# A change to a kernel

A Trainium2 kernel in raw Bass. Each change is traced through the code before it is run; then its result is given, and at the end why.

## The inputs

From the reference program:

~~~python
D_MODEL = 1024
BATCH = 1
SEQ = 512
DEPTH = 1
CHUNK = 64
MIX_WIDTH = D_MODEL
A_HEADS = 8
A_KV_HEADS = 2
A_HEAD_DIM = 64
A_WIDTH = A_HEADS * A_HEAD_DIM
WINDOW = 128
WINDOW_CHUNKS = max(1, round(WINDOW / CHUNK))
B_HEADS = 4
B_KEY_DIM = 128
B_VAL_DIM = 128
B_WIDTH = B_HEADS * B_VAL_DIM
ROPE_BASE = 10000.0
GN_EPS = 1e-5
REL_BUCKETS = 32
REL_MAX_DIST = 128
N_GROUPS = 4
EXPERTS_PER_GROUP = 4
N_EXPERTS = N_GROUPS * EXPERTS_PER_GROUP
TOP_K_IN_GROUP = 2
D_EXPERT = 512
RMS_EPS = 1e-6
IN_SPLITS = [A_WIDTH, A_KV_HEADS * A_HEAD_DIM, A_KV_HEADS * A_HEAD_DIM,
             B_HEADS * B_KEY_DIM, B_HEADS * B_KEY_DIM, B_WIDTH, B_WIDTH]
IN_COLS = sum(IN_SPLITS)
kernel_name = "hymba_swa_sink_retention_hier_moe"
_drawn_inputs = setup_inputs
def setup_inputs(seed: int = 0) -> dict:
    key = jax.random.key(seed)
    ks = jax.random.split(key, 17)
    f = jnp.float32
    nrm = lambda k, shape, s: jax.random.normal(k, shape, f) * s
    return {
        "x": nrm(ks[0], (BATCH, SEQ, D_MODEL), 1.0),
        "norm1_g": 1.0 + nrm(ks[1], (DEPTH, D_MODEL), 0.01),
        "w_in": nrm(ks[2], (DEPTH, D_MODEL, IN_COLS), D_MODEL ** -0.5),
        "attn_sinks": nrm(ks[3], (DEPTH, A_HEADS), 0.5),
        "rel_bias": nrm(ks[4], (REL_BUCKETS, A_HEADS), 0.5),
        "ret_gn_g": 1.0 + nrm(ks[5], (DEPTH, B_WIDTH), 0.01),
        "w_out": nrm(ks[6], (DEPTH, MIX_WIDTH, D_MODEL), MIX_WIDTH ** -0.5),
        "norm2_g": 1.0 + nrm(ks[7], (DEPTH, D_MODEL), 0.01),
        "router_group_w": nrm(ks[8], (DEPTH, D_MODEL, N_GROUPS), D_MODEL ** -0.5),
        "router_group_b": nrm(ks[9], (DEPTH, N_GROUPS), 0.01),
        "router_expert_w": nrm(ks[10], (DEPTH, D_MODEL, N_EXPERTS), D_MODEL ** -0.5),
        "router_expert_b": nrm(ks[11], (DEPTH, N_EXPERTS), 0.01),
        "w_gate": nrm(ks[12], (DEPTH, N_EXPERTS, D_MODEL, D_EXPERT), D_MODEL ** -0.5),
        "w_up": nrm(ks[13], (DEPTH, N_EXPERTS, D_MODEL, D_EXPERT), D_MODEL ** -0.5),
        "w_down": nrm(ks[14], (DEPTH, N_EXPERTS, D_EXPERT, D_MODEL), D_EXPERT ** -0.5),
        "final_norm_g": 1.0 + nrm(ks[15], (D_MODEL,), 0.01),
    }
def setup_inputs(seed=0):
    import zlib
    import numpy as np
    out = dict(_drawn_inputs(seed))
    spreads = {}
    factors = {'norm1_g': 3.044,
     'attn_sinks': 64.0,
     'ret_gn_g': 5.344,
     'norm2_g': 4.455,
     'router_group_b': 36.768,
     'router_expert_b': 16.765,
     'final_norm_g': 32.846}
    for name, (base, spread) in spreads.items():
        noise = np.random.default_rng([zlib.crc32(name.encode()), seed]).standard_normal(out[name].shape)
        drawn = base * np.exp(spread * noise) if base else spread * noise
        out[name] = __import__('jax').numpy.asarray(drawn.astype(out[name].dtype))
    for name, factor in factors.items():
        out[name] = (out[name] * factor).astype(out[name].dtype)
    return out
~~~

## The kernel

This version passes the check below. Parts that the changes do not touch are left out, as marked.

~~~python
from contextlib import ExitStack
import math
import numpy as np
import concourse.bass as bass
from concourse import mybir
P = 128
ALU = mybir.AluOpType
ACT = mybir.ActivationFunctionType
F32 = mybir.dt.float32
F32R = mybir.dt.float32r
I32 = mybir.dt.int32
BF16 = mybir.dt.bfloat16
AX_X = mybir.AxisListType.X
D = 1024
S = 512
T = S // P
KD = D // P
CHUNK = 64
A_HEADS, A_DIM = 8, 64
B_HEADS, B_DIM = 4, 128
N_GROUPS, PER_GROUP = 4, 4
E = N_GROUPS * PER_GROUP
F = 512
KF = F // P
N_LOGITS = N_GROUPS + E
# ... lines 26 to 29 left out
WIN = 3 * CHUNK
GRAN = 2048
SEG = 512
NA, NB, NO = 3, 8, 4
N1 = NA + NB + NO
# ... lines 35 to 37 left out
UNITS = (S // P - 1) * E
QUARTER = P // 4
START_FILL = (2, 4, 6, 2, 12)
NO_ROW = 4096
C_IDENT, C_ORDER, C_SLOT, C_DESC, C_KEEP = 0, 128, 256, 320, 340
# ... lines 43 to 45 left out
O_BIAS, O_DECAY, O_ROT = 19456, 20992, 22016
O_P, O_PT = 22528, 23552
# ... lines 48 to 58 left out
RET_SCORE_SLOTS = (18, 20, 27, 29)
MASK_SLOTS = (18, 20, 27, 31)
# ... lines 61 to 68 stand in the diff
    return math.log(1.0 - 2.0 ** (-5.0 - h))
def split_value(g):
    return 4 * (g + 1) if g < N1 + 2 else 4 * (N1 + 2) + (g - N1 - 1)
# ... lines 72 to 77 left out
def build(nc, x, norm1_g, w_in, attn_sinks, rel_bias, ret_gn_g, w_out, norm2_g, rg_w, rg_b, re_w, re_b,
          w_gate, w_up, w_down, final_g, table, out):
    ctx = ExitStack()
    with ctx:
# ... lines 82 to 87 left out
        def sem(name):
            return ctx.enter_context(nc.semaphore(name))
# ... lines 90 to 99 left out
        stat, _ = sb("stat", 48)
        norm_tmp, _ = sb("norm_tmp", 36)
        rbias, _ = sb("rbias", N_LOGITS)
# ... lines 103 to 105 left out
        meta, _ = sb("meta", E * 4, I32)
        count_w, _ = sb("count_w", P)
        over, _ = sb("over", 2 * UNITS + 1, I32)
# ... lines 109 to 114 left out
        ps = ctx.enter_context(nc.psum_tensor("ps", [P, 8, 512], F32))
        def region(o, n):
            return arena[:, o:o + n]
        ident = keep[:, C_IDENT:C_IDENT + P]
        order = keep[:, C_ORDER:C_ORDER + P]
# ... lines 120 to 128 left out
        bias = region(O_BIAS, A_HEADS * WIN).rearrange("p (h j) -> p h j", h=A_HEADS)
# ... lines 130 to 138 left out
        bucket = region(O_SCM, REL_LEN)
        rel_w = region(O_SCM + REL_LEN, 8)
        rel_tab = region(O_SCM + REL_LEN + 8, REL_LEN)
        h_buf = [region(O_P, D), region(O_PT, D)]
# ... lines 143 to 155 stand in the diff
        ht_lo = act_lo[:, :].rearrange("p (k s) -> p k s", k=KD)
        xt = [(act_hi[:, b * D:(b + 1) * D].rearrange("p (k s) -> p k s", k=KD),
               act_lo[:, b * D:(b + 1) * D].rearrange("p (k s) -> p k s", k=KD)) for b in range(2)]
        hid_t = (act_hi[:, 2 * D:2 * D + F].rearrange("p (k s) -> p k s", k=KF),
                 act_lo[:, 2 * D:2 * D + F].rearrange("p (k s) -> p k s", k=KF))
        rw_v = rw[:, :].rearrange("p (k n) -> p k n", k=KD)
        meta_v = meta[:, :].rearrange("p (e f) -> p e f", f=4)
        upper_b, ones_b = count_w[:, 0:P // 2].bitcast(BF16), count_w[:, P // 2:P].bitcast(BF16)
        meta_rec = meta_out[:, :].rearrange("p (t k f) -> p t k f", t=T, k=2)
        sum_sq, rms, eps = stat[:, 0:12], stat[:, 12:24], stat[:, 44:46]
        neg_max, sink_d, p_sum, denom, r_denom = (stat[:, 24 + 4 * i:28 + 4 * i] for i in range(5))
        route = y_buf[0][:, 0:640]
        pair_any = route[:, 488:528].bitcast(BF16)
        at_rank = act_lo[:, 2560:3584].rearrange("p (c r) -> p c r", c=2 * T)
        records = act_lo[:, 3584:4096].rearrange("p (c e f) -> p c e f", c=2 * T, f=4)
# ... lines 171 to 175 left out
        h2_dram = dram("h2_dram", (S, D), F32)
# ... lines 177 to 182 left out
        w_gate_v = w_gate.rearrange("a e (k p) n -> (a e) p k n", p=P)
        w_up_v = w_up.rearrange("a e (k p) n -> (a e) p k n", p=P)
# ... lines 185 to 190 stand in the diff
        w2_in = [sem(f"w2_in{s}") for s in range(RING2)]
        hi_done, lo_done, mm_done = sem("hi_done"), sem("lo_done"), sem("mm_done")
        sq_done, root_done, h_ready, h_turned, h_hi, h_lo = (sem(n) for n in ("sq_done", "root_done", "h_ready", "h_turned", "h_hi", "h_lo"))
        qkv_copied = sem("qkv_copied")
        dve_step, act_step = sem("dve_step"), sem("act_step")
        rel_mm, rel_copied, rel_out, skew_out = sem("rel_mm"), sem("rel_copied"), sem("rel_out"), sem("skew_out")
        s_ready, logit_ready, exp_done, p_turned, pt_copied, o_ready, mix_a = (
            sem(n) for n in ("s_ready", "logit_ready", "exp_done", "p_turned", "pt_copied", "o_ready", "mix_a"))
        sink_exp = sem("sink_exp")
        rot_ready, rot_turned, rot_copied = sem("rot_ready"), sem("rot_turned"), sem("rot_copied")
        v_copied, silu_done, g_ready = sem("v_copied"), sem("silu_done"), sem("g_ready")
# ... lines 202 to 219 stand in the diff
        info_ready, y_scaled = sem("info_ready"), sem("y_scaled")
        y_in = [sem(f"y_in{t}") for t in range(T)]
        o_final, out_sent = sem("o_final"), sem("out_sent")
        zero_set, y_zeroed, y_added, res_added, inv_done = (
            sem(n) for n in ("zero_set", "y_zeroed", "y_added", "res_added", "inv_done"))
        tokens_set, pick_ready, placed = sem("tokens_set"), sem("pick_ready"), sem("placed")
        idx_ready, x3_ready, pool_passed = sem("idx_ready"), sem("x3_ready"), sem("pool_passed")
# ... lines 227 to 232 left out
        def long_lists(eng, unit, first=None, after=None, otherwise=None):
            eng.wait_ge(over_set, 1)
            total = eng.value_load(over[0:1, 2 * UNITS:2 * UNITS + 1], min_val=0, max_val=UNITS)
# ... lines 236 to 274 left out
        def _(sp):
# ... lines 276 to 280 left out
            def load1(g):
# ... lines 282 to 290 left out
                elif g < NA + NB:
                    pair, part, half = (g - NA) // 4, (g - NA) // 2 % 2, (g - NA) % 2
# ... lines 293 to 298 left out
                else:
                    half, cols = (g - NA - NB) % 2, (g - NA - NB) // 2
# ... lines 301 to 314 left out
            for n in range(RING2):
                kind, e = ("g", 0) if n < 2 else (kind_of(n), expert_shift(n))
                if n < RING1:
                    sp.wait_ge(lo_done, split_value(N1 - RING1 + (n - N1) % RING1))
# ... lines 319 to 325 stand in the diff
            with sp.Fori(1, E // 2 - 1) as q:
                for s in range(RING2):
                    sp.wait_ge(lo_done, q * RING2 + (split_value(N1 + s + RING2) - 2 * RING2))
# ... lines 329 to 358 left out
        def _(pool):
# ... lines 360 to 378 left out
            pool.dma_start(bias, bass.AP(skew_dram.tensor, REL_ZERO - CHUNK,
                                         [[A_HEADS * REL_LEN - 1, P], [REL_LEN, A_HEADS], [1, WIN]])
                           ).then_inc(bias_in, 16)
            pool.dma_start(rbias[:, 0:N_GROUPS], bass.AP(rg_b.tensor, 0, [[0, P], [1, N_GROUPS]])).then_inc(rbias_in, 16)
# ... lines 383 to 388 stand in the diff
            pool.wait_ge(m_turned, 2 * T)
            pool.dma_start(gain2, bass.AP(norm2_g.tensor, 0, [[0, P], [1, D]])).then_inc(gain_in, 16)
            for t in range(T):
# ... lines 392 to 405 stand in the diff
                    with pool.If(more > 2):
                        move(P)
                    with pool.Else():
                        move(3 * QUARTER)
                with pool.Else():
                    with pool.If(more > 0):
                        move(2 * QUARTER)
                    with pool.Else():
# ... lines 414 to 420 stand in the diff
                    bounds_check=last_token, oob_is_err=False).then_inc(rows_in[b], 16))
# ... lines 422 to 427 left out
            def traffic(b, e, gather_next, reuse, last=False):
                if gather_next:
                    pool.wait_ge(x_turned, e * 2 + 4)
                    pool.wait_ge(rows_in[1 - b], e * 8 + (16 + 8 * b))
# ... lines 432 to 434 left out
                nc.gpsimd.tensor_copy(row_info[:, 4 * b:4 * b + 3], meta[:, bass.ds(e * 4, 3)]).then_inc(info_ready, 1)
# ... lines 436 to 443 stand in the diff
            for t in range(T):
                for k in range(2):
                    pool.indirect_dma_start(
                        meta_dram, bass.IndirectOffsetOnAxis(ap=slot_idx[:, 2 * t + k:2 * t + k + 1], axis=0),
                        meta_rec[:, t, k, :], None).then_inc(meta_sent, 16)
# ... lines 449 to 459 left out
            def traffic_unit(r, e, c):
# ... lines 461 to 464 left out
                pool.indirect_dma_start(x_rows[0], None, h2_dram, bass.IndirectOffsetOnAxis(ap=ov_row[:, 0:1], axis=0),
                                        bounds_check=last_token, oob_is_err=False).then_inc(ov_rows, 16)
# ... lines 467 to 479 left out
        def _(act):
            def split_piece(g, piece):
                if piece == 0:
                    if g < N1:
                        act.wait_ge(w1_in[slot1(g)], w1_value(g))
                    else:
                        act.wait_ge(w2_in[g - N1], 16)
                    if g >= SPLIT:
                        act.wait_ge(mm_done, used_value(g - SPLIT))
                src, dst, _ = piece_views(g, piece)
                nc.scalar.activation(dst, src, ACT.Copy).then_inc(hi_done, 1)
# ... lines 491 to 501 stand in the diff
            load_root_table()
# ... lines 503 to 516 left out
            def softmax_exp(u):
                w0 = P if u < 2 else CHUNK
                act.wait_ge(logit_ready, u + 1)
                for hh in range(4):
                    nc.scalar.activation(prob[:, hh, w0:], prob[:, hh, w0:], ACT.Exp, bias=neg_max[:, hh:hh + 1],
                                         accum_out=p_sum[:, hh:hh + 1]).then_inc(exp_done, 1)
# ... lines 523 to 533 left out
            def mix_hi(part):
                for t in range(T):
                    act.wait_ge(m_turned, T * part + t + 1)
# ... lines 537 to 549 stand in the diff
                    act.wait_ge(mm_done, tile_value(g, t))
                    nc.scalar.copy(qa_t[:, t, :], ps[:, t, :]).then_inc(qkv_copied, 1)
# ... lines 552 to 568 left out
                if k in ROT_SLOTS:
                    copy_rot(ROT_SLOTS.index(k))
                if k in RET_VALUE_SLOTS:
                    act.wait_ge(gn_var, RET_VALUE_SLOTS.index(k) + 1)
# ... lines 573 to 590 stand in the diff
                act.wait_ge(w2_in[n12], uses)
                act.wait_ge(mm_done, n + (used_value(N1 - SPLIT + n12 + RING2) - n12 - RING2))
                nc.scalar.activation(hi(N1 + n12), raw(n12), ACT.Copy).then_inc(hi_done, 1)
# ... lines 594 to 655 left out
        def _(dve):
            steps = [0]
            def step_done(ins):
                steps[0] += 1
                ins.then_inc(dve_step, 1)
                dve.wait_ge(dve_step, steps[0])
            def split_piece(g, piece):
                dve.wait_ge(hi_done, 4 * g + piece + 1)
                src, src_hi, dst = piece_views(g, piece)
                nc.vector.tensor_tensor(dst, src, src_hi.bitcast(F32), ALU.subtract).then_inc(lo_done, 1)
            def inv_rms(c):
                dve.wait_ge(root_done, c + 1)
                step_done(nc.vector.reciprocal(rms[:, c:c + 1], rms[:, c:c + 1]))
            def row_lo(dst, bank, src_hi, ready, wait, done):
                dve.wait_ge(ready, wait)
                nc.vector.tensor_tensor(dst, ps[:, bank, :].rearrange("p (k s) -> p k s", k=4),
                                        src_hi.bitcast(F32), ALU.subtract).then_inc(done, 1)
# ... lines 673 to 765 left out
            def retention_out(i):
# ... lines 767 to 783 left out
                nc.vector.tensor_tensor(dst, dst, gb[:, :, (i % 2) * B_DIM:(i % 2 + 1) * B_DIM],
                                        ALU.mult).then_inc(mix_b, 1)
            def mix_lo(part):
# ... lines 787 to 795 stand in the diff
                    dve.wait_ge(cos_in, 4 * 16)
# ... lines 797 to 814 left out
                if k in MASK_SLOTS:
                    retention_mask(MASK_SLOTS.index(k))
                if k in RET_VALUE_SLOTS:
# ... lines 818 to 839 stand in the diff
                                        ALU.subtract).then_inc(lo_done, 1)
            def r(o, *dims):
                n = math.prod(dims)
                v = route[:, o:o + n]
# ... lines 844 to 859 stand in the diff
                step_done(nc.vector.tensor_tensor(eq, values, top.unsqueeze(3).to_broadcast(shape), ALU.is_equal))
# ... lines 861 to 892 stand in the diff
            step_done(nc.vector.reciprocal(weight_kt[:, 0, :], w_den))
            step_done(nc.vector.tensor_tensor(weight_kt[:, 1, :], weight_kt[:, 0, :], ratio, ALU.mult))
            step_done(nc.vector.tensor_copy(weight_hi, r(612, 2 * T)))
# ... lines 896 to 922 stand in the diff
            step_done(nc.vector.scalar_tensor_tensor(place_kt, rank_kt, float(E), place_kt, ALU.mult, ALU.add))
            w_f = meta_out[:, :].bitcast(F32).rearrange("p (t k f) -> p k t f", t=T, k=2)
            nc.vector.tensor_copy(w_f[:, :, :, 2], weight_kt)
            nc.vector.tensor_copy(slot_idx[:, :].rearrange("p (t k) -> p k t", k=2),
                                  place_kt.rearrange("p (k t) -> p k t", k=2)).then_inc(slots_ready, 1)
# ... lines 928 to 935 left out
            while shift < UNITS:
                a, b = flags[cur], flags[1 - cur]
                nc.vector.tensor_copy(b[:, 0:shift], a[:, 0:shift])
# ... lines 939 to 947 stand in the diff
                    if c == 0 and not last:
                        rows_lo(1 - b, e * 2 + 3)
                    if c == 1:
                        dve.wait_ge(silu_ready, e + 1)
                        dve.wait_ge(mm_done, e * PER_E + used_value(N1 + 3))
# ... lines 953 to 959 stand in the diff
                    step(b, q * 2 + b)
# ... lines 961 to 1006 left out
        def _(pe):
# ... lines 1008 to 1011 left out
            def turn(bank, blocks):
                for i, blk in enumerate(blocks):
                    ins = nc.tensor.transpose(ps[:, bank, i * P:(i + 1) * P], blk, ident)
                return ins
            def keep_clock(n, bank):
                w = hi(N1)
                for _ in range(n):
                    nc.tensor.matmul(ps[:, bank, :], w[:, 0:P], w[:, 0:SEG], start=True, stop=True)
# ... lines 1020 to 1075 left out
            def retention_scores(i):
# ... lines 1077 to 1083 left out
                for kt in range(T):
                    bank, c0 = ((4, 0), (5, 0), (6, 0), (6, 256))[kt]
# ... lines 1086 to 1100 left out
            def turn_mix(part):
# ... lines 1102 to 1105 left out
                for t in range(T):
                    if part == 0:
# ... lines 1108 to 1126 stand in the diff
                    pe.wait_ge(lo_done, split_value(g))
                if g < 2:
# ... lines 1129 to 1149 left out
                else:
                    half = (g - NA) % 2 if g < NA + NB else (g - NA - NB) % 2
# ... lines 1152 to 1173 left out
            for g, t in STEPS:
# ... lines 1175 to 1186 left out
                if k in RET_SCORE_SLOTS:
                    retention_scores(RET_SCORE_SLOTS.index(k))
                if k in ROT_SLOTS:
# ... lines 1190 to 1206 stand in the diff
            pair_v = pair_any.rearrange("p (t e) -> p t e", e=E)
            nc.tensor.matmul(rank, upper_b, pair_v, start=True, stop=False)
            for t in range(T):
# ... lines 1210 to 1221 stand in the diff
                for a in range(2):
                    turn(4 + a, [x_rows[b][:, (4 * a + i) * P:(4 * a + i + 1) * P] for i in range(4)]
                         ).then_inc(x_turned, 1)
            def product(bank, acts, k0, n, n12, start, stop):
                pe.wait_ge(lo_done, n + (split_value(N1 + n12 + RING2) - n12 - RING2))
                for k in range(4):
                    ins = triple(ps[:, bank, :], acts[0][:, k0 + k, :], acts[1][:, k0 + k, :],
                                 as_chunks(hi(N1 + n12))[:, k, :], as_chunks(lo(N1 + n12))[:, k, :],
                                 start and k == 0, stop and k == 3)
                ins.then_inc(mm_done, 1)
            def step(b, e, first=False, last=False):
# ... lines 1233 to 1257 left out
                    pe.wait_ge(y_scaled, e * 2)
# ... lines 1259 to 1273 stand in the diff
            with pe.Fori(1, E // 2 - 1) as q:
# ... lines 1275 to 1321 left out
    half = B_DIM // 2
# ... lines 1323 to 1355 left out
~~~

## The check

Each version is built for the chip and then run in the instruction-level simulator with its race detector on. The run must end, and the outputs must be finite and agree with the reference within bounds. A version can fail by a data race, a semaphore race, a deadlock, NaN or inf, wrong values, a read of memory that it has not written, or a refusal by the build. The simulator fills memory that was never written with NaN and refuses most reads of bytes that still belong to an earlier tile.

## Change 1, to the kernel above

~~~diff
--- before.py
+++ after.py
@@ -61,8 +61,8 @@
 RET_VALUE_SLOTS = (20, 22, 31, 32)
 RET_BANKS = (7, 4, 7, 4)
 MIX_A_SLOT, MIX_B_SLOT = 31, 35
-TURN_H2_STEPS = ((N1 - 1, 1), (N1 - 1, 2), (N1 - 2, 3))
-LOGIT_STEPS = ((N1 - 2, 2), (N1 - 2, 3), (N1 - 1, 3))
+TURN_X2_STEPS = ((N1 - 3, 1), (N1 - 3, 2), (N1 - 3, 3), (N1 - 2, 0), (N1 - 2, 1), (N1 - 2, 2), (N1 - 2, 3))
+LOGIT_STEPS = ((N1 - 3, 2), (N1 - 3, 3), (N1 - 2, 0), (N1 - 1, 0), (N1 - 1, 1), (N1 - 1, 2), (N1 - 1, 3))
 QK_LAST, VG_LAST = (4, 8), (6, 10)
 SCM_OFF = (0, 512, 896, 1152)
 def log_gamma(h):
@@ -143,13 +143,17 @@
         gain1 = region(O_QKB, D)
         h2_buf = [region(O_XG, D), region(O_XG + D, D)]
         gain2 = region(O_GAIN, D)
-        h2t = [region(O_P, D).rearrange("p (k s) -> p k s", k=KD),
+        x2t = [region(O_P, D).rearrange("p (k s) -> p k s", k=KD),
                region(O_PT, D).rearrange("p (k s) -> p k s", k=KD)]
         x_rows = h2_buf
         sentinel = region(O_MIX, 256).bitcast(I32)
         upper = region(O_MIX + 256, P)
         zeros = region(O_MIX + 3 * D, D)
         tokens = stat[:, 24:24 + T]
+        half_sq, half_mean = stat[:, 28:28 + T], stat[:, 32:32 + T]
+        gain2_col = norm_tmp[:, 0:KD]
+        index_kt = norm_tmp[:, 0:4 * T].rearrange("p (c f) -> p c f", f=2)
+        lg = over[:, 0:T * N_LOGITS].bitcast(F32).rearrange("p (t g j) -> p t g j", t=T, j=PER_GROUP)
         pick = silu_g[:, :].rearrange("p (t s) -> p t s", t=T)
         res_t = res[:, :].rearrange("p (t d) -> p t d", t=T)
         ht_hi = act_hi[:, :].rearrange("p (k s) -> p k s", k=KD)
@@ -185,6 +189,7 @@
         w_down_v = w_down.rearrange("a e (k p) n -> (a e) p k n", p=P)
         x_in = [sem(f"x_in{t}") for t in range(T)]
         rw_in, rbias_in = sem("rw_in"), sem("rbias_in")
+        gain2_col_in, rw_scaled = sem("gain2_col_in"), sem("rw_scaled")
         sinks_in, cos_in, rel_in, bias_in = sem("sinks_in"), sem("cos_in"), sem("rel_in"), sem("bias_in")
         gain1_in, gain_in, keep_in = sem("gain1_in"), sem("gain_in"), sem("keep_in")
         w1_in = [sem(f"w1_in{s}") for s in range(RING1)]
@@ -202,18 +207,18 @@
         rs_ready, scm_ready, ro_ready, mix_b = sem("rs_ready"), sem("scm_ready"), sem("ro_ready"), sem("mix_b")
         m_turned, m_hi, m_lo = sem("m_turned"), sem("m_hi"), sem("m_lo")
         x2_ready, eps_set, gn_var, gn_root = sem("x2_ready"), sem("eps_set"), sem("gn_var"), sem("gn_root")
-        h2_ready, h2_out, h2_turned, h2_copied, lg_ready = (
-            sem(n) for n in ("h2_ready", "h2_out0", "h2_turned", "h2_copied", "lg_ready"))
+        h2_ready, h2_out, x2_turned, x2_copied, lg_ready, half_done = (
+            sem(n) for n in ("h2_ready", "h2_out0", "x2_turned", "x2_copied", "lg_ready", "half_done"))
         h2_out = [h2_out, sem("h2_out1")]
         gate_d, gate_e, pair_ready, rank_ready, slots_ready = (
             sem(n) for n in ("gate_d", "gate_e", "pair_ready", "rank_ready", "slots_ready"))
         counts_set, onehot_ready, lists_made, lists_ready = (
             sem(n) for n in ("counts_set", "onehot_ready", "lists_made", "lists_ready"))
+        weights_set, weights_made, info_made = (sem(n) for n in ("weights_set", "weights_made", "info_made"))
         sent_set, sent_out, meta_set, meta_sent = (
             sem(n) for n in ("sent_set", "sent_out", "meta_set", "meta_sent"))
         rows_in = [sem("rows_in0"), sem("rows_in1")]
         y_sent = [sem("y_sent0"), sem("y_sent1")]
-        xg_zero = sem("xg_zero")
         x_turned, x_hi, x_lo = sem("x_turned"), sem("x_hi"), sem("x_lo")
         silu_ready, hid_ready, hid_turned, hid_hi, hid_lo = (
             sem(n) for n in ("silu_ready", "hid_ready", "hid_turned", "hid_hi", "hid_lo"))
@@ -319,7 +324,7 @@
                 elif n == RING1:
                     sp.wait_ge(m_turned, 2 * T)
                 elif n == O_P // GRAN:
-                    sp.wait_ge(lg_ready, T)
+                    sp.wait_ge(lg_ready, 2 * T)
                 if n in (RING1 + 1, RING1 + 3):
                     sp.wait_ge(h2_out[(n - RING1) // 2], 16)
                 load_expert(kind, e, n % 2, n)
@@ -383,6 +388,8 @@
             pool.dma_start(rbias[:, N_GROUPS:], bass.AP(re_b.tensor, 0, [[0, P], [1, E]])).then_inc(rbias_in, 16)
             pool.dma_start(rw_v[:, :, 0:N_GROUPS], rg_w.rearrange("a (k p) n -> p (a k) n", p=P)).then_inc(rw_in, 16)
             pool.dma_start(rw_v[:, :, N_GROUPS:], re_w.rearrange("a (k p) n -> p (a k) n", p=P)).then_inc(rw_in, 16)
+            pool.dma_start(gain2_col, bass.AP(norm2_g.tensor, 0, [[1, P], [P, KD]]), allow_slow_non_contiguous=True
+                           ).then_inc(gain2_col_in, 16)
             pool.wait_ge(zero_set, 1)
             for b in range(2 * T):
                 pool.dma_start(y_dram[b * P:(b + 1) * P, :], zeros).then_inc(y_zeroed, 16)
@@ -392,14 +399,14 @@
                 pool.wait_ge(h2_ready, t + 1)
                 pool.dma_start(h2_dram[t * P:(t + 1) * P, :], h2_buf[t % 2]).then_inc(h2_out[t % 2], 16)
             pool.dma_start(gain2, bass.AP(final_g.tensor, 0, [[0, P], [1, D]])).then_inc(gain_in, 16)
+            last_token, last_row = pool.to_reg(S - 1), pool.to_reg(2 * S - 1)
             for b in range(2):
                 pool.wait_ge(h2_out[b], 16 * T // 2)
-            pool.wait_ge(h2_turned, 2 * T)
+            pool.wait_ge(lists_ready, 1)
             for b in range(2):
-                nc.gpsimd.memset(x_rows[b], 0.0).then_inc(xg_zero, 1)
-            pool.wait_ge(xg_zero, 2)
-            pool.wait_ge(lists_ready, 1)
-            last_token, last_row = pool.to_reg(S - 1), pool.to_reg(2 * S - 1)
+                pool.indirect_dma_start(x_rows[b], None, h2_dram, bass.IndirectOffsetOnAxis(ap=meta[:, 4 * b:4 * b + 1], axis=0),
+                                        bounds_check=last_token, oob_is_err=False).then_inc(rows_in[b], 16)
+            pool.wait_ge(info_made, 1)
             def by_length(e, move):
                 more = pool.value_load(meta[0:1, bass.ds(e * 4 + 3, 1)], min_val=0, max_val=3)
                 with pool.If(more > 1):
@@ -414,7 +421,7 @@
                         move(QUARTER)
             def gather(b, e):
                 nc.gpsimd.tensor_copy(gather_idx[:, b:b + 1], meta[:, bass.ds(e * 4, 1)]).then_inc(idx_ready, 1)
-                pool.wait_ge(idx_ready, e + 1)
+                pool.wait_ge(idx_ready, e - 1)
                 pool.sem_inc(pool_passed, 1)
                 by_length(e, lambda n: pool.indirect_dma_start(
                     x_rows[b][0:n, :], None, h2_dram, bass.IndirectOffsetOnAxis(ap=gather_idx[0:n, b:b + 1], axis=0),
@@ -436,8 +443,6 @@
                 pool.wait_ge(info_ready, e + 1)
                 if not last:
                     scatter(b, e)
-            for e in range(2):
-                gather(e, e)
             pool.wait_ge(sent_out, 16)
             pool.wait_ge(meta_set, 3)
             pool.wait_ge(slots_ready, 1)
@@ -491,11 +496,12 @@
             def load_root_table():
                 nc.scalar.activation(stat[:, 47:48], eps[:, 0:1], ACT.Sqrt)
             def root_mean_square(c, bank):
+                squares = c if c < T else c + T
                 if c:
-                    act.wait_ge(sq_done, c)
+                    act.wait_ge(sq_done, squares)
                 nc.scalar.activation(ps[:, bank:bank + 2, :], res_t[:, c % T, :].rearrange("p (a b) -> p a b", a=2),
                                      ACT.Square, accum_out=sum_sq[:, c:c + 1]).then_inc(sq_done, 1)
-                act.wait_ge(sq_done, c + 1)
+                act.wait_ge(sq_done, squares + 1)
                 nc.scalar.activation(rms[:, c:c + 1], sum_sq[:, c:c + 1], ACT.Sqrt, bias=eps[:, 0:1],
                                      scale=1.0 / D).then_inc(root_done, 1)
             act.wait_ge(eps_set, 2)
@@ -537,13 +543,27 @@
                     nc.scalar.activation(ht_hi[:, 4 * part:4 * part + 4, t * P:(t + 1) * P],
                                          ps[:, 4 * part + t, :].rearrange("p (k s) -> p k s", k=4),
                                          ACT.Copy).then_inc(m_hi, 1)
-            def copy_h2(t):
-                for b in range(2):
-                    act.wait_ge(h2_turned, 2 * t + b + 1)
-                    if t >= 2 and b == 0:
-                        act.wait_ge(lg_ready, t - 1)
-                    nc.scalar.copy(h2t[t % 2][:, 4 * b:4 * b + 4, :],
-                                   ps[:, 4 + b, :].rearrange("p (k s) -> p k s", k=4)).then_inc(h2_copied, 1)
+            def copy_x2(half, t):
+                act.wait_ge(x2_turned, T * half + t + 1)
+                if t >= 2:
+                    act.wait_ge(lg_ready, T * half + t - 1)
+                nc.scalar.copy(x2t[t % 2][:, 4 * half:4 * half + 4, :],
+                               ps[:, 4 + t % 2, :].rearrange("p (k s) -> p k s", k=4)).then_inc(x2_copied, 1)
+            def half_square(half, t):
+                act.wait_ge(x2_ready, T * half + t + 1)
+                if T * half + t:
+                    act.wait_ge(sq_done, T + T * half + t)
+                total = sum_sq[:, T + t:T + t + 1] if half else half_sq[:, t:t + 1]
+                nc.scalar.activation(ps[:, 7, :], res_t[:, t, half * 512:half * 512 + 512], ACT.Square,
+                                     accum_out=total).then_inc(sq_done, 1)
+                act.wait_ge(sq_done, T + T * half + t + 1)
+                if half == 0:
+                    nc.scalar.activation(half_mean[:, t:t + 1], total, ACT.Identity, bias=eps[:, 0:1],
+                                         scale=1.0 / D).then_inc(half_done, 1)
+                else:
+                    act.wait_ge(half_done, t + 1)
+                    nc.scalar.activation(rms[:, T + t:T + t + 1], total, ACT.Sqrt, bias=half_mean[:, t:t + 1],
+                                         scale=1.0 / D).then_inc(root_done, 1)
             for g, t in STEPS:
                 k = (g - NA) * T + t
                 if g == 1:
@@ -573,18 +593,25 @@
                     nc.scalar.activation(gn_r, bn_mv[:, :, 1], ACT.Sqrt, bias=eps[:, 1:2]).then_inc(gn_root, 1)
                 if k == MIX_B_SLOT:
                     mix_hi(1)
-                if (g, t) == (N1 - 1, T - 1):
-                    copy_h2(T - 2)
-                if g == N1 - 1:
-                    act.wait_ge(x2_ready, T + t + 1)
-                    root_mean_square(T + t, 6)
-                    if 0 < t < T - 1:
-                        copy_h2(t - 1)
+                if g == N1 - 3 and t:
+                    if t >= 2:
+                        copy_x2(0, t - 2)
+                    half_square(0, t - 1)
+                if (g, t) == (N1 - 2, 0):
+                    copy_x2(0, 2)
+                    half_square(0, 3)
+                if (g, t) == (N1 - 1, 0):
+                    copy_x2(0, 3)
+                if g == N1 - 2 and t:
+                    half_square(1, t - 1)
+                if g == N1 - 1 and t:
+                    copy_x2(1, t - 1)
                 if g < N1 - 1:
                     split_piece(g + 2, t)
             for piece in range(4):
                 split_piece(N1 + 1, piece)
-            copy_h2(T - 1)
+            half_square(1, T - 1)
+            copy_x2(1, T - 1)
             act.wait_ge(gate_d, 1)
             nc.scalar.activation(route[:, 620:640], route[:, 620:640], ACT.Exp).then_inc(gate_e, 1)
             def split(n, n12, uses):
@@ -787,9 +814,26 @@
                 for t in range(T):
                     row_lo(ht_lo[:, 4 * part:4 * part + 4, t * P:(t + 1) * P], 4 * part + t,
                            ht_hi[:, 4 * part:4 * part + 4, t * P:(t + 1) * P], m_hi, T * part + t + 1, m_lo)
+            def norm2(t):
+                inv_rms(T + t)
+                if t == 0:
+                    dve.wait_ge(gain_in, 16)
+                if t >= 2:
+                    dve.wait_ge(h2_out[t % 2], 16)
+                nc.vector.scalar_tensor_tensor(h2_buf[t % 2], res_t[:, t, :], rms[:, T + t:T + t + 1], gain2,
+                                               ALU.mult, ALU.mult).then_inc(h2_ready, 1)
+            def logits(t):
+                dve.wait_ge(lg_ready, T + t + 1)
+                return nc.vector.scalar_tensor_tensor(lg[:, t, :, :].rearrange("p g j -> p (g j)"),
+                                                      ps[:, 6, t * N_LOGITS:(t + 1) * N_LOGITS], rms[:, T + t:T + t + 1],
+                                                      rbias[:, :], ALU.mult, ALU.add)
             for g, t in STEPS:
                 k = (g - NA) * T + t
                 if k == 0:
+                    dve.wait_ge(rw_in, 32)
+                    dve.wait_ge(gain2_col_in, 16)
+                    nc.vector.tensor_tensor(rw_v, rw_v, gain2_col.unsqueeze(2).to_broadcast([P, KD, N_LOGITS]),
+                                            ALU.mult).then_inc(rw_scaled, 1)
                     window_mask()
                     dve.wait_ge(sinks_in, 16)
                     dve.wait_ge(keep_in, 16)
@@ -818,22 +862,25 @@
                     retention_out(RET_VALUE_SLOTS.index(k))
                 if k == MIX_B_SLOT:
                     mix_lo(1)
+                    dve.wait_ge(meta_set, 3)
+                    step_done(nc.vector.tensor_scalar(index_kt.rearrange("p (k t) f -> p k t f", k=2),
+                                                      meta_rec[:, :, :, 0:2].rearrange("p t k f -> p k t f"),
+                                                      -float(NO_ROW), None, ALU.add))
+                    dve.wait_ge(rbias_in, 32)
                 if g in (N1 - 3, N1 - 1):
                     cols = (g - N1 + 3) // 2
                     dve.wait_ge(mm_done, tile_value(g, t))
                     v = res_t[:, t, cols * 512:cols * 512 + 512]
                     nc.vector.tensor_tensor(v, v, ps[:, t, :], ALU.add).then_inc(x2_ready, 1)
-                if g == N1 - 1:
-                    inv_rms(T + t)
-                    if t == 0:
-                        dve.wait_ge(gain_in, 16)
-                    if t >= 2:
-                        dve.wait_ge(h2_turned, 2 * (t - 1))
-                        dve.wait_ge(h2_out[t % 2], 16)
-                    nc.vector.scalar_tensor_tensor(h2_buf[t % 2], res_t[:, t, :], rms[:, T + t:T + t + 1], gain2,
-                                                   ALU.mult, ALU.mult).then_inc(h2_ready, 1)
+                if g == N1 - 1 and t < T - 1:
+                    norm2(t)
                 if g < N1 - 1:
                     split_piece(g + 2, t)
+                if (g, t) == (N1 - 2, T - 1):
+                    for tt in range(T - 2):
+                        logits(tt)
+                    for piece in range(2):
+                        split_piece(N1 + 1, piece)
             def split(n, n12):
                 dve.wait_ge(hi_done, n + (split_value(N1 + n12 + RING2) - n12 - RING2))
                 nc.vector.tensor_tensor(lo(N1 + n12), raw(n12), hi(N1 + n12).bitcast(F32),
@@ -844,16 +891,19 @@
                 if len(dims) == 2:
                     return v.rearrange("p (a b) -> p a b", a=dims[0])
                 return v if len(dims) == 1 else v.rearrange("p (a b c) -> p a b c", a=dims[0], b=dims[1])
-            lg, top_1, eq_1, cm_1, hot_1 = r(0, T, 5, 4), r(80, T, 5), r(100, T, 5, 4), r(180, T, 5), r(200, T, 5, 4)
+            top_1, eq_1, cm_1, hot_1 = r(80, T, 5), r(100, T, 5, 4), r(180, T, 5), r(200, T, 5, 4)
             lg_2, top_2, eq_2, cm_2, hot_2 = r(280, T, 4, 4), r(344, T, 4), r(100, T, 4, 4), r(180, T, 4), r(280, T, 4, 4)
             pair_hot, pair_kt = r(360, 2, T * E), r(360, 2 * T, E)
             g_exp, ratio, top_diff, g_sum, w_den = r(620, T, 4), r(636, T), r(540, T, 4), r(556, T), r(560, T)
-            rank_kt, place_kt, index_kt, picked, picked_kt, count = (
-                r(564, 2 * T), r(572, 2 * T), r(580, 2 * T, 2), r(0, 2, T * E), r(0, 2 * T, E), r(596, E))
+            rank_kt, place_kt, picked, picked_kt, count = (
+                r(564, 2 * T), r(572, 2 * T), r(0, 2, T * E), r(0, 2 * T, E), r(596, E))
             weight_kt = r(612, 2, T)
             weight_hi, weight_lo = act_hi[:, 3200:3200 + 2 * T], act_hi[:, 3208:3208 + 2 * T]
             quarters = r(144, E)
             g_hot = hot_1[:, :, 0, :]
+            def rows_lo(b, wait):
+                for a in range(2):
+                    row_lo(xt[b][1][:, 4 * a:4 * a + 4, :], 4 + a, xt[b][0][:, 4 * a:4 * a + 4, :], x_hi, wait + a, x_lo)
             def first_max(values, top, eq, cm, hot, fours):
                 shape = [P, T, fours, 4]
                 step_done(nc.vector.tensor_reduce(top, values, AX_X, ALU.max))
@@ -861,32 +911,44 @@
                 step_done(nc.vector.tensor_tensor(eq, eq, desc[:, 0:fours, :].unsqueeze(1).to_broadcast(shape), ALU.mult))
                 step_done(nc.vector.tensor_reduce(cm, eq, AX_X, ALU.max))
                 step_done(nc.vector.tensor_tensor(hot, eq, cm.unsqueeze(3).to_broadcast(shape), ALU.is_equal))
-            for piece in range(4):
-                split_piece(N1 + 1, piece)
-            dve.wait_ge(rbias_in, 32)
-            dve.wait_ge(lg_ready, T)
-            step_done(nc.vector.tensor_tensor(lg.rearrange("p t g j -> p t (g j)"), ps[:, 0:T, 0:N_LOGITS],
-                                              rbias[:, :].unsqueeze(1).to_broadcast([P, T, N_LOGITS]), ALU.add))
+            logits(T - 2)
+            norm2(T - 1)
+            step_done(logits(T - 1))
             first_max(lg, top_1, eq_1, cm_1, hot_1, 5)
             step_done(nc.vector.scalar_tensor_tensor(lg_2, hot_1[:, :, 1:, :], -1e30, lg[:, :, 1:, :], ALU.mult, ALU.add))
             first_max(lg_2, top_2, eq_2, cm_2, hot_2, 4)
             for k, hot in enumerate((hot_1[:, :, 1:, :], hot_2)):
                 ins = nc.vector.tensor_tensor(pair_hot[:, k, :].rearrange("p (t g j) -> p t g j", t=T, g=4), hot,
                                               g_hot.unsqueeze(3).to_broadcast([P, T, 4, 4]), ALU.mult)
+            nc.vector.memset(pair_any[:, T * E:], 0.0)
             step_done(ins)
-            nc.vector.memset(pair_any[:, T * E:], 0.0)
             nc.vector.tensor_tensor(pair_any[:, 0:T * E], pair_hot[:, 0, :], pair_hot[:, 1, :], ALU.add).then_inc(pair_ready, 1)
+            for f in range(2):
+                nc.vector.tensor_tensor(records[:, :, :, f], pair_kt, index_kt[:, :, f:f + 1].to_broadcast([P, 2 * T, E]),
+                                        ALU.mult)
+            dve.wait_ge(rank_ready, 1)
+            step_done(nc.vector.tensor_tensor(picked, pair_hot, ps[:, 6, 0:T * E].unsqueeze(1).to_broadcast([P, 2, T * E]),
+                                              ALU.mult))
+            step_done(nc.vector.tensor_reduce(rank_kt, picked_kt, AX_X, ALU.add))
+            for c in range(0, 2 * T, 2):
+                nc.vector.tensor_tensor(at_rank[:, c:c + 2, :], order.unsqueeze(1).to_broadcast([P, 2, P]),
+                                        rank_kt[:, c:c + 2].unsqueeze(2).to_broadcast([P, 2, P]),
+                                        ALU.is_equal).then_inc(onehot_ready, 1)
+            dve.wait_ge(lists_made, 1)
+            nc.vector.tensor_scalar(meta_v[:, :, 0:2], ps[:, 7, 0:2 * E].rearrange("p (e f) -> p e f", f=2), float(NO_ROW),
+                                    None, ALU.add).then_inc(lists_ready, 1)
             nc.vector.tensor_tensor(g_exp, lg[:, :, 0, :], top_1[:, :, 0:1].to_broadcast([P, T, 4]), ALU.subtract)
             step_done(nc.vector.tensor_tensor(top_diff, top_2, top_1[:, :, 1:], ALU.subtract))
             step_done(nc.vector.tensor_tensor(top_diff, top_diff, g_hot, ALU.mult))
             nc.vector.tensor_reduce(ratio, top_diff, AX_X, ALU.add).then_inc(gate_d, 1)
-            dve.wait_ge(meta_set, 3)
-            step_done(nc.vector.tensor_scalar(index_kt.rearrange("p (k t) f -> p k t f", k=2),
-                                              meta_rec[:, :, :, 0:2].rearrange("p t k f -> p k t f"),
-                                              -float(NO_ROW), None, ALU.add))
-            for f in range(2):
-                nc.vector.tensor_tensor(records[:, :, :, f], pair_kt, index_kt[:, :, f:f + 1].to_broadcast([P, 2 * T, E]),
-                                        ALU.mult)
+            for piece in range(2, 4):
+                split_piece(N1 + 1, piece)
+            step_done(nc.vector.tensor_copy(count, ps[:, 6, T * E:(T + 1) * E]))
+            step_done(nc.vector.tensor_scalar(quarters, count, float(QUARTER), None, ALU.is_gt))
+            for i in (2, 3):
+                step_done(nc.vector.scalar_tensor_tensor(quarters, count, float(QUARTER * i), quarters,
+                                                         ALU.is_gt, ALU.add))
+            nc.vector.tensor_copy(meta_v[:, :, 3:4], quarters.unsqueeze(2))
             dve.wait_ge(gate_e, 1)
             step_done(nc.vector.tensor_reduce(g_sum, g_exp, AX_X, ALU.add))
             step_done(nc.vector.scalar_tensor_tensor(w_den, ratio, 1.0, g_sum, ALU.add, ALU.mult))
@@ -896,27 +958,13 @@
             step_done(nc.vector.tensor_tensor(weight_lo, r(612, 2 * T), weight_hi.bitcast(F32), ALU.subtract))
             for f, part in ((2, weight_hi), (3, weight_lo)):
                 nc.vector.tensor_tensor(records[:, :, :, f], pair_kt,
-                                        part.bitcast(F32).unsqueeze(2).to_broadcast([P, 2 * T, E]), ALU.mult)
-            dve.wait_ge(rank_ready, 1)
-            step_done(nc.vector.tensor_tensor(picked, pair_hot, ps[:, 6, 0:T * E].unsqueeze(1).to_broadcast([P, 2, T * E]),
-                                              ALU.mult))
-            step_done(nc.vector.tensor_reduce(rank_kt, picked_kt, AX_X, ALU.add))
-            for c in range(0, 2 * T, 2):
-                nc.vector.tensor_tensor(at_rank[:, c:c + 2, :], order.unsqueeze(1).to_broadcast([P, 2, P]),
-                                        rank_kt[:, c:c + 2].unsqueeze(2).to_broadcast([P, 2, P]),
-                                        ALU.is_equal).then_inc(onehot_ready, 1)
-            step_done(nc.vector.tensor_copy(count, ps[:, 6, T * E:(T + 1) * E]))
-            step_done(nc.vector.tensor_scalar(quarters, count, float(QUARTER), None, ALU.is_gt))
-            for i in (2, 3):
-                step_done(nc.vector.scalar_tensor_tensor(quarters, count, float(QUARTER * i), quarters,
-                                                         ALU.is_gt, ALU.add))
-            nc.vector.tensor_copy(meta_v[:, :, 3:4], quarters.unsqueeze(2))
-            dve.wait_ge(lists_made, 1)
-            lists = ps[:, 7, 0:E * 4].rearrange("p (e f) -> p e f", f=4)
-            nc.vector.tensor_scalar(meta_v[:, :, 0:2], lists[:, :, 0:2], float(NO_ROW), None, ALU.add)
-            nc.vector.tensor_reduce(meta_v[:, :, 2:3].bitcast(F32), lists[:, :, 2:4].unsqueeze(2), AX_X,
-                                    ALU.add).then_inc(lists_ready, 1)
+                                        part.bitcast(F32).unsqueeze(2).to_broadcast([P, 2 * T, E]),
+                                        ALU.mult).then_inc(weights_set, 1)
             split(2, 2)
+            dve.wait_ge(weights_made, 1)
+            nc.vector.tensor_reduce(meta_v[:, :, 2:3].bitcast(F32), ps[:, 3, 0:2 * E].rearrange("p (e f) -> p e f", f=2)
+                                    .unsqueeze(2), AX_X, ALU.add).then_inc(info_made, 1)
+            rows_lo(0, 1)
             step_done(nc.vector.tensor_tensor(picked, pair_hot, slot_base.unsqueeze(1).to_broadcast([P, 2, T * E]),
                                               ALU.mult))
             step_done(nc.vector.tensor_reduce(place_kt, picked_kt, AX_X, ALU.add))
@@ -939,9 +987,6 @@
                 step_done(nc.vector.tensor_tensor(b[:, shift:], a[:, shift:], a[:, 0:UNITS - shift], ALU.add))
                 shift, cur = 2 * shift, 1 - cur
             nc.vector.tensor_copy(over[:, UNITS + 1:2 * UNITS + 1], flags[cur]).then_inc(over_set, 1)
-            def rows_lo(b, wait):
-                for a in range(2):
-                    row_lo(xt[b][1][:, 4 * a:4 * a + 4, :], 4 + a, xt[b][0][:, 4 * a:4 * a + 4, :], x_hi, wait + a, x_lo)
             def step(b, e, last=False):
                 for c in range(2 if last else PER_E):
                     split(e * PER_E + 4 + c, (4 + PER_E * b + c) % RING2)
@@ -953,7 +998,6 @@
                         nc.vector.tensor_tensor(hid[:, :], silu_g[:, :], ps[:, 1, :], ALU.mult).then_inc(hid_ready, 1)
                     if c == (1 if last else 2):
                         row_lo(hid_t[1], 6, hid_t[0], hid_hi, e + 1, hid_lo)
-            rows_lo(0, 1)
             split(3, 3)
             with dve.Fori(0, E // 2 - 1) as q:
                 for b in range(2):
@@ -1108,19 +1152,22 @@
                         pe.wait_ge(silu_done, T + t + 1)
                     turn(4 * part + t, [mix[:, t, part * 512 + i * P:part * 512 + (i + 1) * P] for i in range(4)]
                          ).then_inc(m_turned, 1)
-            def turn_h2(t):
-                pe.wait_ge(h2_ready, t + 1)
-                for b in range(2):
-                    if t:
-                        pe.wait_ge(h2_copied, 2 * (t - 1) + b + 1)
-                    turn(4 + b, [h2_buf[t % 2][:, (4 * b + i) * P:(4 * b + i + 1) * P] for i in range(4)]
-                         ).then_inc(h2_turned, 1)
-            def logits(t):
-                pe.wait_ge(rw_in, 32)
-                pe.wait_ge(h2_copied, 2 * (t + 1))
-                for k in range(KD):
-                    ins = nc.tensor.matmul(ps[:, t, 0:N_LOGITS], h2t[t % 2][:, k, :], rw_v[:, k, :],
-                                           start=(k == 0), stop=(k == KD - 1))
+            def turn_x2(n):
+                half, t = n // T, n % T
+                pe.wait_ge(x2_ready, n + 1)
+                if n >= 2:
+                    pe.wait_ge(x2_copied, n - 1)
+                turn(4 + t % 2, [res_t[:, t, (4 * half + i) * P:(4 * half + i + 1) * P] for i in range(4)]
+                     ).then_inc(x2_turned, 1)
+            def logits(n):
+                half, t = n // T, n % T
+                if n == 0:
+                    pe.wait_ge(rw_scaled, 1)
+                pe.wait_ge(x2_copied, n + 1)
+                for k in range(4 * half, 4 * half + 4):
+                    ins = nc.tensor.matmul(ps[:, 6, t * N_LOGITS:(t + 1) * N_LOGITS], x2t[t % 2][:, k, :], rw_v[:, k, :],
+                                           start=(n == 0 and k == 0), stop=(n == 2 * T - 1 and k == KD - 1),
+                                           skip_group_check=True)
                 ins.then_inc(lg_ready, 1)
             def tile_product(g, t):
                 if t == 0 and g >= 2:
@@ -1190,17 +1237,16 @@
                     turn_rot(ROT_SLOTS.index(k))
                 if k == MIX_B_SLOT:
                     turn_mix(1)
-                if (g, t) in TURN_H2_STEPS:
-                    turn_h2(TURN_H2_STEPS.index((g, t)))
+                if (g, t) in TURN_X2_STEPS:
+                    turn_x2(TURN_X2_STEPS.index((g, t)))
                 if (g, t) in LOGIT_STEPS:
                     logits(LOGIT_STEPS.index((g, t)))
             pe.wait_ge(lo_done, split_value(N1))
-            pe.wait_ge(x2_ready, 2 * T)
-            keep_clock(8, 3)
-            turn_h2(T - 1)
-            keep_clock(4, 3)
-            logits(T - 1)
-            keep_clock(18, 5)
+            keep_clock(4, 0)
+            turn_x2(2 * T - 1)
+            keep_clock(4, 0)
+            logits(2 * T - 1)
+            keep_clock(15, 0)
             pe.wait_ge(pair_ready, 1)
             pe.wait_ge(counts_set, 2)
             rank = ps[:, 6, 0:(T + 1) * E].rearrange("p (t e) -> p t e", e=E)
@@ -1210,12 +1256,18 @@
                 ins = nc.tensor.matmul(rank[:, t + 1:, :], ones_b, pair_v[:, t:t + 1, :].to_broadcast([P, T - t, E]),
                                        start=False, stop=(t == T - 1))
             ins.then_inc(rank_ready, 1)
-            keep_clock(16, 5)
-            for c in range(2 * T):
-                pe.wait_ge(onehot_ready, c // 2 + 1)
-                ins = nc.tensor.matmul(ps[:, 7, 0:E * 4], at_rank[:, c, :], records[:, c, :, :].rearrange("p e f -> p (e f)"),
-                                       start=(c == 0), stop=(c == 2 * T - 1))
-            ins.then_inc(lists_made, 1)
+            keep_clock(6, 0)
+            def list_fields(bank, f):
+                for c in range(2 * T):
+                    if f == 0:
+                        pe.wait_ge(onehot_ready, c // 2 + 1)
+                    ins = nc.tensor.matmul(ps[:, bank, 0:2 * E].rearrange("p (e f) -> p e f", f=2), at_rank[:, c, :],
+                                           records[:, c, :, f:f + 2], start=(c == 0), stop=(c == 2 * T - 1))
+                return ins
+            list_fields(7, 0).then_inc(lists_made, 1)
+            keep_clock(14, 0)
+            pe.wait_ge(weights_set, 2)
+            list_fields(3, 2).then_inc(weights_made, 1)
             def turn_rows(b, in_wait, bank_wait):
                 pe.wait_ge(rows_in[b], in_wait)
                 pe.wait_ge(x_lo, bank_wait)
@@ -1259,15 +1311,14 @@
                 c = 2 if last else 4
                 product(2, hid_t, 0, *at(c), True, True)
                 product(3, hid_t, 0, *at(c + 1), True, True)
-            keep_clock(27, 5)
-            pe.wait_ge(lists_ready, 1)
+            keep_clock(8, 0)
             pe.wait_ge(rows_in[0], 16)
-            pe.wait_ge(h2_copied, 2 * T)
             for a in range(2):
                 turn(4 + a, [x_rows[0][:, (4 * a + i) * P:(4 * a + i + 1) * P] for i in range(4)]).then_inc(x_turned, 1)
-            keep_clock(8, 7)
+            keep_clock(4, 0)
+            pe.wait_ge(x_lo, 1)
+            product(0, xt[0], 0, 0, 0, True, False)
             pe.wait_ge(x_lo, 2)
-            product(0, xt[0], 0, 0, 0, True, False)
             product(0, xt[0], 4, 1, 1, False, True)
             step(0, 0, first=True)
             step(1, 1)
~~~

### Trace

1. Hunks in order.
 - Step tables: `TURN_X2_STEPS` (7), `LOGIT_STEPS` (7).
 - Views: `x2t` at O_P/O_PT; `half_sq`, `half_mean` in `stat[28:36]`; `gain2_col`, `index_kt` in `norm_tmp`; `lg` moved into `over`.
 - Semaphores: `gain2_col_in`, `rw_scaled`, `x2_turned`, `x2_copied`, `half_done`, `weights_set`, `weights_made`, `info_made`; `xg_zero` gone.
 - SP: slot at O_P waits `lg_ready` 8.
 - Pool: gain column DMA, full gathers for experts 0 and 1 straight from `meta`, `idx_ready` wait e-1, first gathers removed.
 - ACT: squares by halves into bank 7, `copy_x2` from banks 4 and 5.
 - DVE: router weights scaled, logits scaled by rms from bank 6, `norm2`, routing chain reordered, list made in two parts.
 - PE: `turn_x2`, `logits` into bank 6, `list_fields` in banks 7 and 3, clock fillers in bank 0.

2. Step order. With N1=15, the `x2_ready` increments occur at g=12 and g=14. `turn_x2(4)` sits at (13,1) and waits `x2_ready` 5, which comes from (14,0). Does that hang? STEPS is left out, but the old tables put `turn_h2(0)` at (14,1) and its `logits(0)` at (13,2), so tiles of 13 and 14 alternate: (13,0),(14,0),(13,1),(14,1)... Then turns 4, 5, 6 follow tiles (14,0), (14,1), (14,2). Turn 7 follows the loop. No cycle.

3. Counts for the transposes. Turn n uses bank 4+n%2 and waits `x2_copied` n-1, so copy n-2 of that bank is done. Copy (0,2) waits `lg_ready` 1 and copy (0,3) waits 2. Copy (1,0) has no such wait, but it waits `x2_turned` 5; turn 4 is issued after logits(2), and the Trainium skill states that matmuls complete in program order. Copy (1,2) waits 5 and copy (1,3) waits 6. Each buffer is free when rewritten.

4. Sum of squares. The first norm leaves `sq_done` at 4. Half squares n=0..7 take it to 12, each waiting 4+n and then 5+n. The final norm has c=8, squares=12, so it waits 12 and then 13. `root_done` reaches 5 to 8 with half=1, matching `inv_rms(T+t)`. The mean is half/D + eps + other half/D, which is right. Bank 7 is written after `x2_ready` 1, which DVE issues after `mix_lo(1)` has read banks 4 to 7.

5. Accumulation in bank 6. Only n=0, k=0 has start; columns t*20 to t*20+20 are disjoint. Half 0 of each t overwrites where bits are clear and half 1 adds. That is the idiom the Trainium skill gives for groups sharing a bank. Sizes: 80 words in `over`, which has 97.

6. Bank 6 being read. DVE `logits(0)` waits `lg_ready` 5 and reads columns 0:20; PE logits(5) and (6) write columns 20:60 and wait only `x2_copied`. After the loop DVE `logits(2)` waits 7 while PE logits(7) writes 60:80. Does a line order them? Logits(7) follows `x2_ready` 8, so it is after DVE's first two reads, but nothing shown orders it after `logits(2)`, nor logits(6) after `logits(0)`. The bytes are disjoint; the bank and quadrants are the same, which the Trainium skill calls a collision if simultaneous. This stands as a possible fault that depends on timing and on whether the detector works by bank.

7. Column views. `gain2_col` is DMAed and waited with `gain2_col_in` 16 before the scaling, and PE waits `rw_scaled` 1. `index_kt` (16 words of `norm_tmp`) is written after k=35, past the gain column's read and the last retention output. `half_mean` reuses attention statistics, finished by slot 31.

8. Gathers. `x_rows` are read for all 128 rows after both `h2_out` counts reach 32 and `lists_ready` 1. Empty list places: a zero sum plus NO_ROW = 4096, out of bounds and skipped, leaving the old h2 rows, which are finite. The removed memset is therefore not needed for NaN. `idx_ready`: first later gather is e=2, waits 1. The overlap of `meta` columns 0:2, 2 and 3 is by disjoint words; `info_made` 1 covers the later reads on Pool.

9. The reordered routing chain on DVE. Scratch placements come from `v = route[:, o:o + n]`:
 - `top_1 = r(80, T, 5)` takes words 80 to 99.
 - `picked = r(0, 2, T * E)` takes 2*64 = 128 words, 0 to 127.
 - `hot_1` takes 200 to 279, `top_2` 344 to 359, `top_diff` 540 to 555.
 In the old order `g_exp`, `top_diff` and `ratio` were computed before `rank_ready` was waited, so `top_1` was dead when `picked` was written.

10. In the new order, after `dve.wait_ge(rank_ready, 1)` comes `nc.vector.tensor_tensor(picked, pair_hot, ps[:, 6, 0:T * E]...)`, then ranks, one-hots and `lists_ready`. Only then comes `nc.vector.tensor_tensor(g_exp, lg[:, :, 0, :], top_1[:, :, 0:1]...)`, followed by `tensor_tensor(top_diff, top_2, top_1[:, :, 1:], ...)`. Does something restore `top_1`? No statement between writes 80 to 99. Moving `lg` to `over` protects `lg` only.

11. What the reads then find. Word 80+5t, the group maximum of token tile t, holds `picked[k=1, t'=1, e=0, 5, 10, 15]`: a rank where that expert is the second choice and 0 elsewhere. The expert maxima in the other words are likewise ranks or zeros. So `g_exp` is exp(lg - 0) or exp(lg - rank) and `g_sum` is not relative to the maximum, while `weight = 1/((1 + ratio) * g_sum)` assumes that it is. `ratio` becomes exp(top_2 - 0 or rank) in place of exp(top_2 - top_1). Norm gain 4.455 makes the logits several units wide, so weights are off by large factors for nearly every token. Ranks inside the first two tiles of one expert are some tens at most in an ordinary draw, so the exponentials and reciprocals stay finite.

12. Remaining places. `pair_any` (488:528), `quarters` (144:160) and `count` (596:612) miss live data; `hot_1` at 200:280 survives for `g_hot`. `list_fields(3, 2)` waits `weights_set` 2, and bank 3 was read before `x2_ready` 8. `product(0, ...)` with chunks 0 to 3 needs only `x_lo` 1. Row selection does not use `top_1` after the overwrite, so lists and indices are right while the gate weights are not.

13. Weighing. The loss of `top_1` under `picked` is on one in-order engine and happens on every schedule. The bank 6 overlap in step 6 is only possible, on disjoint bytes. The forecast is a finished run with finite but wrong outputs, with a bank race as second choice.

Verdict before the run: it gives wrong values (chance of passing: 4 in 100).

### Result

The version failed with a data race.

~~~text
PsumBankConflict: PSUM bank conflict (core 0): DVE READ(ps) and the earlier PE WRITE(ps) both use PSUM bank 6, partitions 0-31, and nothing orders them: the earlier instruction is PE instruction #1139 and engine DVE is only synchronized with PE instructions through #1135.
Prior Instruction I-4089 :  PE Matmult out=[dt.float32@ps_set+3092:[[4096, 128], [1, 20]]] in=[dt.float32@rw_60_set+140:[[160, 128], [1, 20]], dt.float32@arena_55_set+24448:[[27648, 128], [1, 128]]] start_tensor_calc=False stop_tensor_calc=False tile_size=(128, 128) tile_position=(0, 0)  update:S[lg_ready]++1
Current Instruction I-2374 : DVE TensorScalarPtr wait:S[lg_ready]>=5 out=[dt.float32@over_65_set:[[97, 128], [1, 20]]] in=[dt.float32@ps_set+3072:[[4096, 128], [1, 20]], dt.float32@stat_57_set+16:[[48, 128], [1, 1]], dt.float32@rbias_59_set:[[20, 128], [1, 20]]] op0=AluOpType.mult reverse0=False op1=AluOpType.add reverse1=False apply_transpose=False is_tensor_scalar_addr=False is_scalar_tensor_tensor=True is_tensor_tensor_scan=False negate_second_output=False 
~~~

## Trying a fix

Step 6 found it: DVE `logits(0)` (`lg_ready` 5, offset 3072) races PE #1139, `logits(5)` (offset 3092), in bank 6. Every DVE read needs `lg_ready` 8, after the last `x2_ready`. Steps 9 to 11's `top_1` loss is mended too: it swaps places with `cm_1`/`cm_2`.

~~~diff
--- before.py
+++ after.py
@@ -824,5 +824,5 @@
                                                ALU.mult, ALU.mult).then_inc(h2_ready, 1)
             def logits(t):
-                dve.wait_ge(lg_ready, T + t + 1)
+                dve.wait_ge(lg_ready, 2 * T)
                 return nc.vector.scalar_tensor_tensor(lg[:, t, :, :].rearrange("p g j -> p (g j)"),
                                                       ps[:, 6, t * N_LOGITS:(t + 1) * N_LOGITS], rms[:, T + t:T + t + 1],
@@ -878,6 +878,4 @@
                     split_piece(g + 2, t)
                 if (g, t) == (N1 - 2, T - 1):
-                    for tt in range(T - 2):
-                        logits(tt)
                     for piece in range(2):
                         split_piece(N1 + 1, piece)
@@ -892,6 +890,6 @@
                     return v.rearrange("p (a b) -> p a b", a=dims[0])
                 return v if len(dims) == 1 else v.rearrange("p (a b c) -> p a b c", a=dims[0], b=dims[1])
-            top_1, eq_1, cm_1, hot_1 = r(80, T, 5), r(100, T, 5, 4), r(180, T, 5), r(200, T, 5, 4)
-            lg_2, top_2, eq_2, cm_2, hot_2 = r(280, T, 4, 4), r(344, T, 4), r(100, T, 4, 4), r(180, T, 4), r(280, T, 4, 4)
+            top_1, eq_1, cm_1, hot_1 = r(180, T, 5), r(100, T, 5, 4), r(80, T, 5), r(200, T, 5, 4)
+            lg_2, top_2, eq_2, cm_2, hot_2 = r(280, T, 4, 4), r(344, T, 4), r(100, T, 4, 4), r(80, T, 4), r(280, T, 4, 4)
             pair_hot, pair_kt = r(360, 2, T * E), r(360, 2 * T, E)
             g_exp, ratio, top_diff, g_sum, w_den = r(620, T, 4), r(636, T), r(540, T, 4), r(556, T), r(560, T)
@@ -912,7 +910,8 @@
                 step_done(nc.vector.tensor_reduce(cm, eq, AX_X, ALU.max))
                 step_done(nc.vector.tensor_tensor(hot, eq, cm.unsqueeze(3).to_broadcast(shape), ALU.is_equal))
-            logits(T - 2)
             norm2(T - 1)
-            step_done(logits(T - 1))
+            for t in range(T):
+                ins = logits(t)
+            step_done(ins)
             first_max(lg, top_1, eq_1, cm_1, hot_1, 5)
             step_done(nc.vector.scalar_tensor_tensor(lg_2, hot_1[:, :, 1:, :], -1e30, lg[:, :, 1:, :], ALU.mult, ALU.add))
~~~

All four reads now follow the eighth `lg_ready`, so no logit matmul remains to meet them; rank matmuls wait `pair_ready`. `norm2(T - 1)` needs only ACT's root, so no cycle arises. `top_1` in words 180 to 199 clears `picked` (0 to 127) and `quarters`, while `cm` is dead before `picked`. The risk is an ordering fault later in the rearranged routing, likely in left-out code. Chance of passing: 72 in 100.

The patched version passed the check.

The patch cures the conflict, since every bank 6 logit write precedes the reads, and gives up the two early reads. Restoring the old place of `g_exp` and `top_diff`, before `picked`, would also save `top_1`; no run tested that, or the `top_1` hunk alone. The try's "Every DVE read needs `lg_ready` 8" is too strong: an early read could stay if every later logit matmul into bank 6 waited for it. That was not run either. The forecast's "`norm2(T - 1)` needs only ACT's root" is false: it also waits `h2_out[t % 2]` for 16. The patched version was not run on a chip.

## Why change 1 failed

The rule that decides is the check's, by PSUM bank and partitions; the Trainium skill's PSUM page agrees: a TensorE write and a VectorE read of one bank and quadrant at once raise `PSUM_COLLISION`, disjoint columns included, and mostly give the reader wrong data. A chip would be harmed whenever the two overlap; that was not run. Before the change each token tile had its own bank, and `dve.wait_ge(lg_ready, T)` preceded the read.

The trace in hindsight. Step 6 found this pair and the bank rule but closed on "a possible fault that depends on timing and on whether the detector works by bank". Step 13 then ranked it below the overwritten `top_1`. The check's race detector looks for accesses that nothing orders, and the message shows that it does so by PSUM bank, so the missing order already decided the case. The early read also comes before `picked` is written, so it is met first. The printed `dve.wait_ge(lg_ready, T + t + 1)` and the PE's `logits`, which waits only for `x2_copied` after its first call, showed that later writes to the bank could meet the read.

Step 6's other pairs are right too: the DVE's `logits(0)` against the PE's `logits(6)`, and the read waiting 7 against `logits(7)`. It does not name the read waiting 6, which is unordered against `logits(6)` as well. The one wait for 8 removes them.

The fault of steps 9 to 11 holds by the code, and the patched version lacks it. Its effect on the outputs was not run, since the first message stopped the version earlier. Step 11 has one slip there: words 96 to 99 of `top_1` fall on `picked` for the third token tile (t'=2), so the ranks are not all from the first two tiles. Step 4 has a slip as well: by `if T * half + t:` the first half square has no wait for `sq_done` 4. It plays no part in the failure.

To carry over. When several accumulating products are packed into one PSUM bank and another engine starts reading before the last of them, check that every write to that bank, in the quadrants that the read touches, is ordered before or after the read, not only the writes to its own columns. An unordered pair there outranks a value fault that comes later in the program.
